# Two-layer trunk with attention, gated linear recurrence and feed-forward blocks

A Trainium2 kernel in raw Bass, and a series of changes to it. Each change is traced through the code, then its result is given.

The kernel keeps the residual for 512 tokens in SBUF and runs an attention mixer, a feed-forward block, a gated recurrent mixer and a second feed-forward block. Weights arrive as 104 numbered units of 256 columns in a two-slot ring: the Sync engine loads `raw`, the Scalar engine writes `whi`, the Vector engine writes `wlo`, and the Tensor engine multiplies the split operands into PSUM banks and adds one to `unit_done` per unit. The Scalar and Vector engines evacuate the banks and do softmax, normalisation and decay arithmetic, while the Pool engine adds squares and builds level keys. Buffers of different stages share SBUF bytes through `phase`. Every order between engines is an explicit semaphore wait, many of them with targets that depend on a loop index, and `Steps` counts named steps on one semaphore.

## The inputs

The reference program's inputs, by name, type and shape:

~~~text
x: float32 [1, 512, 1024]
norm_gains: float32 [2, 4, 1024]
att_w_in: float32 [1, 1024, 3072]
att_lambda: float32 [1, 4, 64]
att_subln: float32 [1, 128]
att_w_out: float32 [1, 1024, 1024]
rec_w_in: float32 [1, 1024, 4096]
rec_lower_bounds: float32 [1, 1024]
rec_gnorm: float32 [1, 128]
rec_w_out: float32 [1, 1024, 1024]
ffn_w_in: float32 [2, 1024, 5632]
ffn_w_out: float32 [2, 2816, 1024]
~~~

## The kernel

This version passes the check below. Parts that the changes do not touch are left out, as marked.

~~~python
from contextlib import ExitStack
import numpy as np
import concourse.bass as bass
from concourse import mybir
P = 128
F32 = mybir.dt.float32
F32R = mybir.dt.float32r
U8 = mybir.dt.uint8
ALU = mybir.AluOpType
ACT = mybir.ActivationFunctionType
AXX = mybir.AxisListType.X
D = 1024
T = 512
KT = D // P
TT = T // P
HD = 64
SCALE = HD ** -0.5
FFN = 2816
FT = FFN // P
UC = 256
EPS = 1e-6
LAMBDA_INIT = 0.8 - 0.6 * float(np.exp(-0.3 * 0.0))
BIG = 1e30
CH = 128
LEVELS = (64, 32, 16, 8, 4, 2, 1)
NL = len(LEVELS)
EXP_LN = "natural_log_exp_and_others"
ATT_IN = 0
ATT_OUT = ATT_IN + 12
FFN_IN = (ATT_OUT + 4, ATT_OUT + 4 + 22 + 12 + 16 + 4)
FFN_OUT = (FFN_IN[0] + 22, FFN_IN[1] + 22)
REC_IN = FFN_OUT[0] + 12
REC_OUT = REC_IN + 16
UNITS = FFN_OUT[1] + 12
C_GAIN, C_SUB, C_GN, C_LB, C_ALL = 0, 64, 65, 66, 74
class Steps:
    def __init__(self, sem, names):
        self.sem, self.names, self.k = sem, names, 0
        self.at = {n: k + 1 for k, n in enumerate(names)}
        assert len(self.at) == len(names)
    def wait(self, eng, name, i=0):
        eng.wait_ge(self.sem, i * len(self.names) + self.at[name])
    def done(self, ins, name):
        assert self.names[self.k % len(self.names)] == name, (name, self.names[self.k % len(self.names)])
        self.k += 1
        ins.then_inc(self.sem, 1)
def trunk(nc, x, norm_gains, att_w_in, att_lambda, att_subln, att_w_out, rec_w_in,
          rec_lower_bounds, rec_gnorm, rec_w_out, ffn_w_in, ffn_w_out,
          cos_t, sin_t, mask_a, mask_b, ident_in, level_masks, out):
    with ExitStack() as ctx:
        def sb(name, shape, dt=F32):
            return ctx.enter_context(nc.sbuf_tensor(name, shape, dt))
        def sem(name):
            return ctx.enter_context(nc.semaphore(name))
        def phase(*items):
            with ExitStack() as e:
                return [e.enter_context(nc.sbuf_tensor(n, s, d)) for n, s, d in items]
        bank = [ctx.enter_context(nc.psum_tensor(f"bank{i}", [P, T], F32)) for i in range(8)]
        xres = sb("xres", [P, KT, T])
        act_hi = sb("act_hi", [P, KT, T], F32R)
        (act_lo,) = phase(("act_lo", [P, KT, T], F32R))
        mix_ffn = sb("mix_ffn", [P, KT, T])
        raw = sb("raw", [P, 2, 8, UC])
        whi = sb("whi", [P, 2, 8, UC], F32R)
        wlo = sb("wlo", [P, 2, 8, UC], F32R)
        ident = sb("ident", [P, P])
        ones = sb("ones", [P, P])
        eps_col = sb("eps_col", [P, 1])
        one_col = sb("one_col", [P, 1])
        pad = sb("pad", [P, 8])
        cols = sb("cols", [P, C_ALL])
        rB = sb("rB", [P, T])
        rM = sb("rM", [P, T])
        rT = sb("rT", [P, TT])
        ln_tmp = sb("ln_tmp", [P, T])
        lnT_tmp = sb("lnT_tmp", [P, TT])
        sq_ring = sb("sq_ring", [P, 2, T])
        xsq = sb("xsq", [P, T])
        (msq,) = (sb("msq", [P, T]),)
# ... lines 80 to 107 left out
        gate, og = phase(
            ("_rv", [P, TT, D], F32), ("_rm", [P, NL, P], U8), ("_rz", [P, 2 * T], F32),
            ("_lb", [P, 5, 8], F32), ("_ro", [P, TT, D], F32), ("gate", [P, 2, TT, UC], F32),
            ("og", [P, 2, TT, UC], F32))[-2:]
        raw_in = [sem("raw_in0"), sem("raw_in1")]
        w_hi = sem("w_hi")
        w_lo = sem("w_lo")
        unit_done = sem("unit_done")
        x_in_sem = [sem(f"x_in{t}") for t in range(TT)]
        rmask_ready = sem("rmask_ready")
        ident_in_sem, small_in, rope_in, masks_in, rmask_in = (
            sem("ident_in"), sem("small_in"), sem("rope_in"), sem("masks_in"), sem("rmask_in"))
        setup = sem("setup")
        colsT, colsR = sem("colsT"), sem("colsR")
        lam_v, lam_a, lam_t = sem("lam_v"), sem("lam_a"), sem("lam_t")
        xT_done = sem("xT_done")
        x_new = sem("x_new")
        x_hi, x_lo = sem("x_hi"), sem("x_lo")
        x_sq, x_acc = sem("x_sq"), sem("x_acc")
# ... lines 127 to 151 left out
        def weight_rows(w, k0, nk, col):
            return w.rearrange("(k p) n -> p k n", p=P)[:, k0:k0 + nk, bass.ds(col, UC)]
        def load(sp, pair, slot, src):
            if not (isinstance(pair, int) and pair == 0):
                sp.wait_ge(w_lo, pair * 2 + (slot - 1))
            nk = src.shape[1]
            sp.dma_start(raw[:, slot, 0:nk, :], src).then_inc(raw_in[slot], 16)
# ... lines 159 to 165 left out
        def split_hi(act, pair, slot, halves=False):
            if isinstance(pair, int) and pair * 2 + slot >= UNITS:
                return
            if not (isinstance(pair, int) and pair == 0):
                act.wait_ge(unit_done, pair * 2 + (slot - 1))
            act.wait_ge(raw_in[slot], pair * 16 + 16)
            nc.scalar.activation(of_unit(whi, slot, halves), of_unit(raw, slot, halves), ACT.Copy).then_inc(w_hi, 1)
        def split_lo(dve, pair, slot, halves=False):
            if isinstance(pair, int) and pair * 2 + slot >= UNITS:
                return
            dve.wait_ge(w_hi, pair * 2 + slot + 1)
            nc.vector.tensor_tensor(of_unit(wlo, slot, halves), of_unit(raw, slot, halves),
                                    fview(of_unit(whi, slot, halves)), ALU.subtract).then_inc(w_lo, 1)
        def unit_features(pe, pair, slot, nk, hi, lo, banks, k0=0, first=True, last=True,
# ... lines 180 to 183 left out
            for k in range(nk):
                if ready is not None:
                    pe.wait_ge(ready[0], ready[1] + k0 + k + 1)
                for m in range(2):
# ... lines 188 to 194 left out
                    mm = nc.tensor.matmul(o, pick(wlo), hi[:, k0 + k, :], start=False,
                                          stop=last and k == nk - 1)
            mm.then_inc(unit_done, 1)
        def unit_tokens(pe, pair, slot, banks, ready=None, free=None):
            pe.wait_ge(w_lo, pair * 2 + slot + 1)
            if free is not None:
                pe.wait_ge(*free)
            for k in range(KT):
                if ready is not None:
                    pe.wait_ge(ready[0], ready[1] + k + 1)
                for t in range(TT):
# ... lines 206 to 211 left out
                    mm = nc.tensor.matmul(o, a_hi, wlo[:, slot, k, :], start=False,
                                          stop=k == KT - 1, skip_group_check=True)
            mm.then_inc(unit_done, 1)
        def gain(row, c):
            return cols[:, C_GAIN + row * KT + c:C_GAIN + row * KT + c + 1]
        def tile_act(act, b, c):
# ... lines 218 to 221 left out
            dst = xsq[:, :] if c == 0 else sq_ring[:, c % 2, :]
            nc.scalar.activation(dst, xres[:, c, :], ACT.Square).then_inc(x_sq, 1)
        def tile_lo(dve, b, c):
            dve.wait_ge(x_hi, KT * b + c + 1)
            nc.vector.scalar_tensor_tensor(out=act_lo[:, c, :], in0=xres[:, c, :], scalar=gain(2 * b, c),
                                           in1=fview(act_hi[:, c, :]), op0=ALU.mult,
                                           op1=ALU.subtract).then_inc(x_lo, 1)
        def squares_pool(pool, b):
            for c in range(1, KT):
                pool.wait_ge(x_sq, KT * b + c + 1)
                if c > 1:
                    pool.wait_ge(x_acc, 7 * b + c - 1)
                nc.gpsimd.tensor_tensor(xsq[:, :], xsq[:, :], sq_ring[:, c % 2, :], ALU.add).then_inc(x_acc, 1)
# ... lines 235 to 241 left out
        def stat_act(act, b):
            act.wait_ge(stat_mm, b + 1)
            nc.scalar.activation(ln_tmp[:, :], bank[4][:, :], ACT.Ln, scale=1.0 / D, bias=eps_col[:, :])
            nc.scalar.activation(lnT_tmp[:, :], bank[5][:, 0:TT], ACT.Ln, scale=1.0 / D,
                                 bias=eps_col[:, :]).then_inc(stat_ln, 1)
            act.wait_ge(stat_ln, b + 1)
            nc.scalar.activation(rB[:, :], ln_tmp[:, :], ACT.Exp, scale=-0.5)
            nc.scalar.activation(rT[:, :], lnT_tmp[:, :], ACT.Exp, scale=-0.5).then_inc(r_ready, 1)
        def mixer_evac_act(act, b, mix, unit, tile, banks):
            act.wait_ge(unit_done, unit + 1)
            for m in range(2):
                if not (isinstance(tile, int) and tile == 0):
# ... lines 254 to 257 left out
        def mixer_zero_dve(dve, b):
            if b > 1:
                dve.wait_ge(m_mm, b - 1)
            nc.vector.memset(msq[:, :], 0.0).then_inc(m_acc, 1)
        def mixer_sum_dve(dve, b, tile):
            for m in range(2):
                dve.wait_ge(m_evac, tile + (KT * (b - 1) + m + 1))
                dve.wait_ge(m_acc, tile + (9 * (b - 1) + m + 1))
                nc.vector.tensor_tensor(msq[:, :], msq[:, :], sq_ring[:, m, :], ALU.add).then_inc(m_acc, 1)
        def post_pe(pe, b):
            pe.wait_ge(m_acc, 9 * b)
            nc.tensor.matmul(bank[4][:, :], ones[:, :], msq[:, :], start=True, stop=True).then_inc(m_mm, 1)
        def post_act(act, b):
            act.wait_ge(m_mm, b)
            nc.scalar.activation(ln_tmp[:, :], bank[4][:, :], ACT.Ln, scale=1.0 / D,
                                 bias=eps_col[:, :]).then_inc(m_ln, 1)
# ... lines 274 to 292 left out
        def _(sp):
            for t in range(TT):
                sp.dma_start(x_in[:, t, :], x[0, t * P:(t + 1) * P, :]).then_inc(x_in_sem[t], 16)
            w = att_w_in[0]
            for pair, (a, b) in enumerate(((0, 512), (256, 768), (1536, 2048), (1792, 2304),
                                           (1024, 1280), (2560, 2816))):
                load(sp, pair, 0, weight_rows(w, 0, KT, a))
                load(sp, pair, 1, weight_rows(w, 0, KT, b))
            load(sp, ATT_OUT // 2, 0, weight_rows(att_w_out[0], 0, KT, 0))
            load(sp, ATT_OUT // 2, 1, weight_rows(att_w_out[0], 0, KT, UC))
            def stage(r, pair):
                for half in range(2):
                    sp.dma_start(
                        qk_st[32 * half:32 * half + 32, r % 2, :, :],
                        rope[32 * r:32 * r + 32, bass.ds(pair, 1), :, half, :]
                        .rearrange("p a q t -> p (a q) t")).then_inc(qk_in[r % 2], 16)
            sp.wait_ge(rope_out, 16)
            stage(0, 0)
            stage(1, 0)
            with sp.Fori(0, 2) as g:
                for n, r in enumerate((2, 3, 0, 1)):
                    sp.wait_ge(sc_done, g * 16 + 4 * (n + 1))
                    stage(r, g + (1 if n >= 2 else 0))
            for h in range(10, 16):
                sp.wait_ge(bsc_done, 8 * ((h - 10) // 2) + 7 + h % 2)
                stage(h % 4, h // 4)
            load(sp, ATT_OUT // 2 + 1, 0, weight_rows(att_w_out[0], 0, KT, 2 * UC))
            load(sp, ATT_OUT // 2 + 1, 1, weight_rows(att_w_out[0], 0, KT, 3 * UC))
            for layer in range(2):
                w1, w2 = ffn_w_in[layer], ffn_w_out[layer]
                with sp.Fori(0, FFN // UC) as i:
                    load(sp, i + FFN_IN[layer] // 2, 0, weight_rows(w1, 0, KT, i * UC))
                    load(sp, i + FFN_IN[layer] // 2, 1, weight_rows(w1, 0, KT, i * UC + FFN))
                with sp.Fori(0, 2) as i:
                    for v in range(6):
                        m, kc = divmod(v, 3)
                        load(sp, i * 3 + (FFN_OUT[layer] // 2 + v // 2), v % 2,
                             weight_rows(w2, 8 * kc, min(8, FT - 8 * kc), i * (2 * UC) + m * UC))
                if layer == 0:
                    w = rec_w_in[0]
                    with sp.Fori(0, 2) as i:
                        for s in range(2):
                            load(sp, i + REC_IN // 2, s, weight_rows(w, 0, KT, i * (2 * UC) + (2 * D + s * UC)))
                    sp.wait_ge(m_mm, 2)
                    sp.dma_start(qb_sb[:, :, :].rearrange("p a t -> p (a t)")[:, 0:NL * P], level_masks).then_inc(rmask_in, 16)
                    with sp.Fori(0, 4) as i:
                        for s in range(2):
                            load(sp, i + (REC_IN // 2 + 2), s, weight_rows(w, 0, KT, i * UC + s * D))
                    with sp.Fori(0, 2) as i:
                        for s in range(2):
                            load(sp, i + (REC_IN // 2 + 6), s, weight_rows(w, 0, KT, i * (2 * UC) + (3 * D + s * UC)))
                    with sp.Fori(0, 2) as i:
                        for s in range(2):
                            load(sp, i + REC_OUT // 2, s, weight_rows(rec_w_out[0], 0, KT, i * (2 * UC) + s * UC))
            for half in range(2):
                sp.wait_ge(y_copied, 4 * half + 4)
                cs = slice(half * T, half * T + T)
                sp.dma_start(out[0].rearrange("(a p) d -> p a d", p=P)[:, :, cs], y_out[:, :, cs]).then_inc(y_out_sem, 16)
            sp.wait_ge(y_out_sem, 32)
        H_STEPS_T = ["keT0", "keT1", "diag0", "diag1"] + [f"lev{l}_{a}" for l in range(NL) for a in range(2)] \
            + ["u0", "u1", "o0", "o1"]
        H_STEPS_S = ["diag0", "diag1"] + [f"lev{l}_{a}" for l in range(NL) for a in range(2)]
        EV = ["qgate", "forget", "key", "scan", "dke", "d0", "qb", "ke", "d1", "mq0", "d2", "mq1", "d3",
              "mq2", "mq3", "d4", "d5", "mq4", "d6", "mq5", "mq6"]
        EA = ["qe", "ql", "qs", "fe", "fl", "fs", "g", "eb", "ebl", "eke"] \
# ... lines 358 to 367 left out
        FV = ["g0", "g1", "u0", "h0", "u1", "h1", "lo0", "lo1"]
        FA = ["s0", "s1", "hi0", "hi1"]
# ... lines 370 to 378 left out
        def _(pe):
# ... lines 380 to 434 left out
            def o_transposes(slot, b):
                for i in range(TT):
                    last = tr(bank[b][:, i * P:(i + 1) * P], o_st[:, slot, i, :], ident[:, :])
                last.then_inc(oT_done, 1)
            pe.wait_ge(v_evac, 4)
            with pe.Fori(0, 2) as g:
                for n in range(16 + 3):
# ... lines 442 to 529 left out
            def qf_pair(j):
                for s in range(2):
                    unit_features(pe, j + (REC_IN // 2 + 2), s, KT, act_hi, act_lo, 2 * s,
                                  free=(rv_evac, 3 + s) if isinstance(j, int) else (s_qf, j * 2 + (s - 1)))
            def heads(j):
                for a in range(2):
                    ev.wait(pe, "ke", j)
                    for c in range(3):
                        last = tr(bank[4 + a][:, c * P:(c + 1) * P], ke_sb[:, a, c * P:(c + 1) * P], ident[:, :])
                    ht.done(last, f"keT{a}")
                for a in range(2):
                    for c in range(TT):
                        cs = slice(c * P, (c + 1) * P)
                        last = mm(bank[6 + a][:, cs], k_sb[:, a, cs], q_sb[:, a, cs], start=True, stop=True)
                    ht.done(last, f"diag{a}")
                for l in range(NL):
                    for a in range(2):
                        if a == 0:
                            ev.wait(pe, f"mq{l}", j)
                            ep.wait(pe, f"mk{l}", j)
                        hs.wait(pe, f"diag{a}" if l == 0 else f"lev{l - 1}_{a}", j)
                        for c in range(TT):
                            m = m_sb[:, l % 4, a, c * P:(c + 1) * P]
                            last = mm(bank[6 + a][:, c * P:(c + 1) * P], m, m, start=True, stop=True)
                        ht.done(last, f"lev{l}_{a}")
                for a in range(2):
                    hk.wait(pe, f"keT{a}", j)
                    for c in range(3):
                        last = mm(bank[4 + a][:, c * P:(c + 1) * P], keT[:, a, c, :],
                                  rv[:, c, bass.ds(j * UC + a * P, P)], start=True, stop=True)
                    ht.done(last, f"u{a}")
                for a in range(2):
                    hs.wait(pe, f"lev{NL - 1}_{a}", j)
                    ho.wait(pe, f"s3_{a}", j)
                    for c in range(TT):
                        cs = slice(c * P, (c + 1) * P)
                        last = mm(bank[6 + a][:, cs], att[:, a, cs], rv[:, c, bass.ds(j * UC + a * P, P)],
                                  start=True, stop=c == 0)
                        if c:
                            last = mm(bank[6 + a][:, cs], qb_sb[:, a, cs], state[:, a, c - 1, :],
                                      start=False, stop=True)
                    ht.done(last, f"o{a}")
                hk.wait(pe, "osq1", j)
            def gates(u, free):
                unit_tokens(pe, REC_IN // 2 + 6 + u // 2, u % 2, 2 * (u % 2), free=free)
# ... lines 575 to 602 left out
        def _(pool):
            g = nc.gpsimd
            g.memset(ones[:, :], 1.0)
            g.memset(eps_col[:, :], EPS)
            g.memset(one_col[:, :], 1.0).then_inc(setup, 1)
            squares_pool(pool, 0)
            def rope_add(p):
                for s in range(2):
                    dst = rope[:, bass.ds(p, 1), s, :, :].rearrange("p a h t -> p (a h) t")
                    pool.wait_ge(rope_mul, p * 2 + (s + 1))
                    g.tensor_tensor(dst[:, 0, :], rtmp[:, s, 0, :], rtmp[:, s, 1, :], ALU.subtract).then_inc(rope_out, 1)
                    g.tensor_tensor(dst[:, 1, :], rtmp[:, s, 2, :], rtmp[:, s, 3, :], ALU.add).then_inc(rope_out, 1)
            with pool.Fori(0, 4) as p:
                rope_add(p)
            squares_pool(pool, 1)
            pool.wait_ge(m_mm, 2)
            g.memset(rzero[:, :], 1.0).then_inc(setup, 1)
            pool.wait_ge(setup, 2)
            g.memset(rzero[:, :].rearrange("p (c t) -> p c t", t=CH)[:, :, 0:1], 0.0).then_inc(setup, 1)
            squares_pool(pool, 2)
            def level_keys(j):
                for l, L in enumerate(LEVELS):
                    ea.wait(pool, f"es{l}", j)
                    if l >= 4:
                        ht.wait(pool, f"lev{l - 4}_1", j)
                    elif not isinstance(j, int):
                        ht.wait(pool, f"lev{l + 4 if l < 3 else 3}_1", j - 1)
                    v = lambda ap: ap.rearrange("p a t -> p (a t)").rearrange("p (b h t) -> p b h t", h=2, t=L)[:, :, 0, :]
                    ep.done(g.tensor_tensor(v(m_sb[:, l % 4]), v(e_sb[:, l % 2]), v(k_sb[:, :, :]), ALU.mult), f"mk{l}")
            level_keys(0)
            with pool.Fori(1, 4) as j:
                level_keys(j)
            squares_pool(pool, 3)
        @block.scalar
        def _(act):
            A = nc.scalar.activation
# ... lines 639 to 646 left out
            act.dma_start(sinr[:, :], sin_t).then_inc(rope_in, 16)
            act.dma_start(mskA[:, :], mask_a).then_inc(masks_in, 16)
            act.dma_start(mskB[:, :], mask_b).then_inc(masks_in, 16)
            act.wait_ge(colsT, 1)
            A(cols[:, :], bank[7][:, 0:C_ALL], ACT.Copy).then_inc(colsR, 1)
# ... lines 652 to 657 left out
            A(lam_s[0:1, 2:4], lam_s[0:1, 0:2], ACT.Exp).then_inc(lam_a, 1)
            split_hi(act, 0, 1, True)
            stat_act(act, 0)
            split_hi(act, 1, 0, True)
            with act.Fori(1, 3) as p:
                split_hi(act, p, 1, True)
                split_hi(act, p + 1, 0, True)
            split_hi(act, 3, 1, True)
            split_hi(act, 4, 0)
            def tokens_evac(u, unit, dst, base, count, stat):
                act.wait_ge(r_ready, stat + 1)
                act.wait_ge(unit_done, unit + 1)
                for t in range(TT):
                    last = A(dst[:, t, base:base + UC], bank[2 * (u % 2) + t // 2][:, (t % 2) * UC:(t % 2 + 1) * UC],
                             ACT.Copy, scale=rT[:, t:t + 1])
                last.then_inc(count, 1)
            for u in range(4):
                pair = 4 + u // 2
                if u % 2 == 0:
                    split_hi(act, pair, 1)
                tokens_evac(u, 8 + u, vtok, u * UC, v_evac, 0)
                if u % 2 == 0:
                    split_hi(act, pair + 1, 0)
            def a_exp(g, n):
                r, i = divmod(n, 4)
                act.wait_ge(neg_done, g * 16 + (n + 1))
                if n >= 4:
                    act.wait_ge(pT_done, g * 16 + (n - 3))
                A(prob[:, n % 4, 0:(i + 1) * P], negs[:, n % 2, 0:(i + 1) * P], ACT.Exp, scale=-1.0,
                  bias=nmax[:, r, i:i + 1], accum_out=rsum[:, r, i:i + 1]).then_inc(p_done, 1)
            def a_pT(g, n):
                i = n % 4
                act.wait_ge(pT_done, g * 16 + (n + 1))
                if n >= 2:
                    act.wait_ge(pv_done, g * 16 + (n - 1))
                A(probT[:, n % 2, 0:(i + 1) * P], bank[2 + n % 2][:, 0:(i + 1) * P], ACT.Copy).then_inc(pT_act, 1)
            def o_hi(c, b, count, scale=1.0):
                act.wait_ge(oT_done, count)
                A(act_hi[:, bass.ds(c, 1), :].rearrange("p a t -> p (a t)"), bank[b][:, :], ACT.Copy,
                  scale=scale).then_inc(oa_hi, 1)
# ... lines 698 to 726 left out
            with act.Fori(0, 2) as g:
# ... lines 728 to 734 left out
                for q in range(2):
                    o_hi(g * 2 + (4 + q), 4 + q, g * 2 + (5 + q), scale=lam_s[:, 6:7])
            def out_projection(base, b, mix):
                for u in range(4):
                    if u % 2 == 0:
# ... lines 740 to 782 left out
            ffn(0)
            for u in range(4):
                pair = REC_IN // 2 + u // 2
                if u % 2 == 0:
                    split_hi(act, pair, 1)
                if u == 0:
                    stat_act(act, 2)
                    act.wait_ge(lb_v, 1)
                    A(lb[:, 1, :], lb[:, 0, :], ACT.Exp).then_inc(lb_a, 1)
                tokens_evac(u, REC_IN + u, rv, u * UC, rv_evac, 2)
                if u % 2 == 0:
                    split_hi(act, pair + 1, 0)
            flat = lambda ap: ap.rearrange("p a t -> p (a t)")
            blocks = lambda ap, L: flat(ap).rearrange("p (b h t) -> p b h t", h=2, t=L)
            def level_exps(j, ls):
                for l in ls:
                    ev.wait(act, f"d{l}", j)
                    for x, h, sgn in (("et", 1, 1.0), ("es", 0, -1.0)):
                        v = blocks(e_sb[:, l % 2], LEVELS[l])[:, :, h, :]
                        ea.done(A(v, v, ACT.Exp, scale=sgn), f"{x}{l}")
            def gates_and_decays(j):
                for x, src, e, s in (("q", q_sb, 0, 1), ("f", k_sb, 1, 2)):
# ... lines 805 to 810 left out
                    ea.done(A(v, v, ACT.Exp, scale=-1.0), f"{x}s")
                ev.wait(act, "key", j)
                ea.done(A(flat(e_sb[:, 1]), flat(e_sb[:, 1]), ACT.Ln), "g")
                ev.wait(act, "scan", j)
                ea.done(A(flat(qb_sb[:, :, :]), flat(b_sb[:, :, :]), ACT.Exp), "eb")
                ea.done(A(ebl[:, :, :], b_sb[:, :, :].rearrange("p a (c t) -> p a c t", t=CH)[:, :, :, CH - 1], ACT.Exp), "ebl")
                ev.wait(act, "dke", j)
                ea.done(A(flat(ke_sb[:, :, :]), flat(ke_sb[:, :, :]), ACT.Exp, scale=-1.0), "eke")
                level_exps(j, range(4))
            def heads(j):
                for a in range(2):
                    ht.wait(act, f"keT{a}", j)
                    hk.done(A(keT[:, a, :, :].rearrange("p c t -> p (c t)"), bank[4 + a][:, 0:3 * P], ACT.Copy), f"keT{a}")
                level_exps(j, range(4, NL))
                for a in range(2):
                    ht.wait(act, f"o{a}", j)
                    v = bank[6 + a][:, :].rearrange("p (c t) -> p c t", c=TT)
                    hk.done(A(ro[:, :, bass.ds(j * UC + a * P, P)], v, ACT.Copy), f"ocopy{a}")
                    if a:
                        ho.wait(act, "ss0", j)
                    elif not isinstance(j, int):
                        pass
                    hk.done(A(r_sq[:, :], bank[6 + a][:, :], ACT.Square), f"osq{a}")
# ... lines 834 to 848 left out
            def gate_silu(u):
                act.wait_ge(unit_done, REC_IN + 12 + u + 1)
                if u >= 2:
                    act.wait_ge(g_mul, 8 * (u - 1))
# ... lines 853 to 866 left out
            ffn(1)
            for c in range(KT):
                act.wait_ge(yT_done, c + 1)
                b = (0, 1, 2, 3, 5, 6, 7, 4)[c]
                A(y_out[:, :, c * P:(c + 1) * P], bank[b][:, :].rearrange("p (a f) -> p a f", a=TT), ACT.Copy).then_inc(y_copied, 1)
        @block.vector
        def _(dve):
            V = nc.vector
            TTo, STT, TS = V.tensor_tensor, V.scalar_tensor_tensor, V.tensor_scalar
            turn = [0]
            def waited(dve):
                turn[0] += 1
                k = turn[0] % 8
                V.memset(pad[:, k:k + 1], 0.0)
            dve.wait_ge(small_in, 16 * 5)
            TTo(lam_in[0:1, 0, :], lam_in[0:1, 0, :], lam_in[0:1, 1, :], ALU.mult)
            TTo(lam_in[0:1, 2, :], lam_in[0:1, 2, :], lam_in[0:1, 3, :], ALU.mult).then_inc(lam_v, 1)
            dve.wait_ge(lam_v, 1)
            V.tensor_reduce(lam_s[0:1, 0:2], lam_in[0:1, :, :].rearrange("p (a b) d -> p a b d", b=2)[:, :, 0, :],
                            axis=AXX, op=ALU.add).then_inc(lam_v, 1)
            for c in range(KT + 1):
                if c < KT:
                    dve.wait_ge(xT_done, c + 1)
# ... lines 890 to 899 left out
            dve.wait_ge(colsR, 1)
            TS(lam_s[:, 6:7], cols[:, C_SUB:C_SUB + 1], 1.0 - LAMBDA_INIT, None, ALU.mult).then_inc(lam_v, 1)
            split_lo(dve, 0, 1, True)
            dve.wait_ge(r_ready, 1)
            dve.wait_ge(rope_in, 32)
            TTo(cosr[:, :], cosr[:, :], rB[:, :], ALU.mult)
            TTo(sinr[:, :], sinr[:, :], rB[:, :], ALU.mult).then_inc(rope_tab, 1)
            dve.wait_ge(rope_tab, 1)
            def rotate(p, next_qk=True):
                for s in range(2):
                    if s == 1:
                        split_lo(dve, p + 1, 0, next_qk)
                    dve.wait_ge(unit_done, p * 2 + (s + 1))
                    if not (isinstance(p, int) and p == 0):
                        dve.wait_ge(rope_out, p * 4 + (2 * s - 2))
# ... lines 915 to 925 left out
            split_lo(dve, 5, 1)
            split_lo(dve, 6, 0)
            def scores_out(n_slot, b, msk, i, stat, count):
                N = (i + 1) * P
                V.tensor_tensor_reduce(out=negs[:, n_slot, 0:N], in0=bank[b][:, 0:N], in1=msk[:, T - N:T],
                                       scale=-SCALE, scalar=3e38, op0=ALU.add, op1=ALU.min,
                                       accum_out=stat).then_inc(count, 1)
            def a_neg(g, n):
                r, i = divmod(n, 4)
                dve.wait_ge(sc_done, g * 16 + (n + 1))
                if n >= 2:
                    dve.wait_ge(p_done, g * 16 + (n - 1))
                waited(dve)
                scores_out(n % 2, n % 2, mskA, i, nmax[:, r, i:i + 1], neg_done)
            def a_pT(g, n):
                dve.wait_ge(pT_done, g * 16 + (n + 1))
                dve.wait_ge(pv_done, g * 16 + (n - 1))
                V.tensor_copy(probT[:, n % 2, :], bank[2 + n % 2][:, :]).then_inc(pT_dve, 1)
            def a_out(g, r):
                dve.wait_ge(p_done, g * 16 + 4 * (r + 1))
                V.reciprocal(rinv[:, r, :], rsum[:, r, :]).then_inc(rinv_done, 1)
                dve.wait_ge(rinv_done, g * 4 + (r + 1))
                dve.wait_ge(pv_done, g * 16 + 4 * (r + 1))
                TTo(o_st[:, r // 2, :, HD * (r % 2):HD * (r % 2 + 1)],
                    bank[4 + r % 2][:, 0:TT * HD].rearrange("p (i d) -> p i d", i=TT),
                    rinv[:, r, :].unsqueeze(2).to_broadcast([P, TT, HD]), ALU.mult).then_inc(o_done, 1)
            def o_lo(c, b, count, scale=1.0):
                dve.wait_ge(oa_hi, count)
                dst, hi = (t[:, bass.ds(c, 1), :].rearrange("p a t -> p (a t)") for t in (act_lo, act_hi))
                STT(out=dst, in0=bank[b][:, :], scalar=scale, in1=fview(hi), op0=ALU.mult,
                    op1=ALU.subtract).then_inc(oa_lo, 1)
            dve.wait_ge(masks_in, 32)
            dve.wait_ge(rope_out, 16)
            with dve.Fori(0, 2) as g:
                for n in range(16 + 5):
                    if n < 16:
                        a_neg(g, n)
                    if n >= 2 and n < 18 and (n - 2) % 4 == 3:
                        a_pT(g, n - 2)
                    if n >= 5 and (n - 5) % 4 == 3:
                        a_out(g, (n - 5) // 4)
                for h in range(2):
                    o_lo(g * 2 + h, 6 + h, g * 2 + (h + 1))
            def b_neg(g, n):
                q, i = divmod(n, 4)
                for s in range(2):
                    dve.wait_ge(bsc_done, g * 16 + (2 * n + s + 1))
                    if n >= 2:
                        dve.wait_ge(bp_done, g * 16 + (2 * (n - 2) + s + 1))
                    k = 2 * (n % 2) + s
                    waited(dve)
                    scores_out(k, k, mskB, i, nmax[:, 2 * q + s, i:i + 1], bneg_done)
            def b_weights(g, n):
                q, i = divmod(n, 4)
                N = (i + 1) * P
                r0, r1 = rinv[:, 2 * q, i:i + 1], rinv[:, 2 * q + 1, i:i + 1]
                p0, p1 = prob[:, 2 * (n % 2), 0:N], prob[:, 2 * (n % 2) + 1, 0:N]
                dve.wait_ge(bp_done, g * 16 + (2 * n + 2))
                bw.done(V.reciprocal(rinv[:, 2 * q:2 * q + 2, i], rsum[:, 2 * q:2 * q + 2, i]), "rinv")
                bw.wait(dve, "rinv", g * 8 + n)
                bw.done(TTo(r1, r1, lam_s[:, 5:6], ALU.mult), "lrinv")
                bw.wait(dve, "lrinv", g * 8 + n)
                bw.done(TS(p1, p1, r1, None, ALU.mult), "scaled")
                bw.wait(dve, "scaled", g * 8 + n)
                bw.done(STT(out=p0, in0=p0, scalar=r0, in1=p1, op0=ALU.mult, op1=ALU.subtract), "w")
# ... lines 991 to 998 left out
            with dve.Fori(0, 2) as g:
# ... lines 1000 to 1006 left out
                for q in range(2):
                    o_lo(g * 2 + (4 + q), 4 + q, g * 2 + (5 + q), scale=lam_s[:, 6:7])
            def out_projection(base, b, mix):
                mixer_zero_dve(dve, b)
                for u in range(4):
# ... lines 1012 to 1016 left out
            def ffn(layer):
# ... lines 1018 to 1020 left out
                def pair(i):
                    split_lo(dve, i + base, 1)
                    if isinstance(i, int):
                        dve.wait_ge(r_ready, b + 1)
                    dve.wait_ge(unit_done, i * 2 + (FFN_IN[layer] + 1))
                    for m in range(2):
                        if not isinstance(i, int):
                            fv.wait(dve, f"lo{m}", i - 1)
                        fv.done(TTo(f_g[:, m, :], bank[m][:, :], rB[:, :], ALU.mult), f"g{m}")
                    split_lo(dve, i + (base + 1), 0)
                    dve.wait_ge(unit_done, i * 2 + (FFN_IN[layer] + 2))
                    for m in range(2):
                        if m:
# ... lines 1034 to 1077 left out
            TS(lb[:, 4, :], lb[:, 3, :], -1.0, 1.0, ALU.mult, ALU.add).then_inc(lb_v, 1)
            split_lo(dve, REC_IN // 2 + 1, 0)
            split_lo(dve, REC_IN // 2 + 1, 1)
            split_lo(dve, REC_IN // 2 + 2, 0)
            flat = lambda ap: ap.rearrange("p a t -> p (a t)")
            blocks = lambda ap, L: flat(ap).rearrange("p (b h t) -> p b h t", h=2, t=L)
            chunks = lambda ap: flat(ap).rearrange("p (c t) -> p c t", t=CH)
            def qf_evac(j):
                for s, dst in ((0, q_sb), (1, k_sb)):
                    dve.wait_ge(unit_done, j * 2 + (REC_IN + 4 + s + 1))
                    for a in range(2):
                        last = TTo(dst[:, a, :], bank[2 * s + a][:, :], rB[:, :], ALU.mult)
                    last.then_inc(s_qf, 1)
            def diff(j, l):
                L = LEVELS[l]
                if l >= 2:
                    ev.wait(dve, f"mq{l - 2}", j)
                    ep.wait(dve, f"mk{l - 2}", j)
                else:
                    ev.wait(dve, "scan", j)
                v = flat(b_sb[:, :, :]).rearrange("p (b t) -> p b t", t=2 * L)
                ev.done(TTo(flat(e_sb[:, l % 2]).rearrange("p (b t) -> p b t", t=2 * L), v,
                            v[:, :, L - 1:L].to_broadcast([P, 2 * T // (2 * L), 2 * L]), ALU.subtract), f"d{l}")
            def queries(j, l):
                ea.wait(dve, f"et{l}", j)
                if l >= 4:
                    ht.wait(dve, f"lev{l - 4}_1", j)
                v = lambda ap: blocks(ap, LEVELS[l])[:, :, 1, :]
                ev.done(TTo(v(m_sb[:, l % 4]), v(e_sb[:, l % 2]), v(q_sb[:, :, :]), ALU.mult), f"mq{l}")
            def gates_and_decays(j):
# ... lines 1108 to 1114 left out
                ev.done(last, "forget")
                ev.wait(dve, "forget", j)
                ev.done(TS(flat(k_sb[:, :, :]), flat(e_sb[:, 1]), -1.0, 1.0, ALU.mult, ALU.add), "key")
                ea.wait(dve, "g", j)
                dve.wait_ge(setup, 3)
                ev.done(V.tensor_tensor_scan(flat(b_sb[:, :, :]), rzero[:, :], flat(e_sb[:, 1]), 0.0,
                                             ALU.mult, ALU.add), "scan")
                ev.wait(dve, "scan", j)
                ev.done(TTo(chunks(ke_sb[:, :, :]), chunks(b_sb[:, :, :]),
                            chunks(b_sb[:, :, :])[:, :, CH - 1:CH].to_broadcast([P, 2 * TT, CH]), ALU.subtract), "dke")
# ... lines 1125 to 1128 left out
                ev.done(TTo(flat(ke_sb[:, :, :]), flat(ke_sb[:, :, :]), flat(k_sb[:, :, :]), ALU.mult), "ke")
                diff(j, 1)
                queries(j, 0)
                diff(j, 2)
                queries(j, 1)
                diff(j, 3)
                queries(j, 2)
                queries(j, 3)
            def select(j, name, l, a):
                ht.wait(dve, name, j)
                v = lambda ap: ap.rearrange("p (c t) -> p c t", t=CH)
                if l is None:
                    hs.done(TTo(v(att[:, a, :]), v(bank[6 + a][:, :]),
                                ident[:, :].unsqueeze(1).to_broadcast([P, TT, P]), ALU.mult), name)
                else:
                    hs.wait(dve, f"diag{a}" if l == 0 else f"lev{l - 1}_{a}", j)
                    if not isinstance(j, int):
                        waited(dve)
                    hs.done(V.copy_predicated(v(att[:, a, :]), rmask[:, l, :].unsqueeze(1).to_broadcast([P, TT, P]),
                                              v(bank[6 + a][:, :])), name)
            def heads(j, then):
                lev = lambda l: [select(j, f"lev{l}_{a}", l, a) for a in range(2)]
                for a in range(2):
                    select(j, f"diag{a}", None, a)
                diff(j, 4)
                lev(0)
                diff(j, 5)
                queries(j, 4)
                lev(1)
                diff(j, 6)
                queries(j, 5)
                lev(2)
                queries(j, 6)
                lev(3)
                if then is not None:
                    ev.wait(dve, "mq6", j)
                    ep.wait(dve, "mk6", j)
                    qf_evac(then)
                for l in (4, 5, 6):
                    lev(l)
                for a in range(2):
                    ht.wait(dve, f"u{a}", j)
                    for c in range(1, 4):
                        u = bank[4 + a][:, (c - 1) * P:c * P]
                        if c == 1:
                            ho.done(V.tensor_copy(state[:, a, 0, :], u), f"s1_{a}")
                        else:
                            ho.wait(dve, f"s{c - 1}_{a}", j)
                            ho.done(STT(out=state[:, a, c - 1, :], in0=state[:, a, c - 2, :],
                                        scalar=ebl[:, a, c - 1:c], in1=u, op0=ALU.mult, op1=ALU.add), f"s{c}_{a}")
                for a in range(2):
                    hk.wait(dve, f"osq{a}", j)
                    ho.done(V.tensor_reduce(r_rs[:, 0, bass.ds(j * 2 + a, 1), :].rearrange("p a c -> p (a c)"),
                                            r_sq[:, :].rearrange("p (c v) -> p c v", c=TT), axis=AXX, op=ALU.add), f"ss{a}")
            dve.wait_ge(rmask_in, 16)
            V.tensor_copy(rmask[:, :, :], flat(qb_sb[:, :, :])[:, 0:NL * P].rearrange("p (l t) -> p l t", l=NL)).then_inc(rmask_ready, 1)
            dve.wait_ge(rmask_ready, 1)
            split_lo(dve, qf, 1)
            qf_evac(0)
            split_lo(dve, qf + 1, 0)
            with dve.Fori(1, 4) as j:
                split_lo(dve, j + qf, 1)
                gates_and_decays(j - 1)
                split_lo(dve, j + (qf + 1), 0)
                heads(j - 1, j)
            split_lo(dve, qf + 4, 1)
# ... lines 1195 to 1208 left out
            def gated_lo(c):
                dve.wait_ge(gT_hi, c + 1)
                STT(out=act_lo[:, c, :], in0=bank[4 + c % 2][:, :], scalar=cols[:, C_GN:C_GN + 1],
                    in1=fview(act_hi[:, c, :]), op0=ALU.mult, op1=ALU.subtract).then_inc(gT_lo, 1)
# ... lines 1213 to 1224 left out
def constants():
# ... lines 1226 to 1228 left out
    cos, sin = (np.tile(f(ang).astype(np.float32), (P // half, 1)) for f in (np.cos, np.sin))
    rel = (T - P) + np.arange(P)[:, None] - np.arange(T)[None, :]
    causal = rel >= 0
    held = sum(((rel <= w) & (rel % d == 0) & causal).astype(np.int64) for w, d in ((128, 1), (512, 4), (2048, 16)))
    mask_a = np.where(held > 0, np.log(np.maximum(held, 1)) / SCALE, -BIG).astype(np.float32)
    mask_b = np.where(causal, 0.0, -BIG).astype(np.float32)
    s, t = np.arange(P)[:, None], np.arange(P)[None, :]
    levels = np.stack([(s // (2 * L) == t // (2 * L)) & (s % (2 * L) < L) & (t % (2 * L) >= L) for L in LEVELS], 1)
    return dict(cos_t=cos, sin_t=sin, mask_a=mask_a, mask_b=mask_b, ident_in=np.eye(P, dtype=np.float32),
                level_masks=levels.reshape(P, NL * P).astype(np.float32))
_INS = ["x", "norm_gains", "att_w_in", "att_lambda", "att_subln", "att_w_out", "rec_w_in",
        "rec_lower_bounds", "rec_gnorm", "rec_w_out", "ffn_w_in", "ffn_w_out"]
def kernel(**inputs):
    import concourse.bacc as bacc
    from concourse.bass_utils import run_bass_kernel_spmd
    nc = bacc.Bacc("TRN2", target_bir_lowering=False, num_devices=1)
    given = {n: np.ascontiguousarray(inputs[n]) for n in _INS} | constants()
    arrays, args = {}, []
    for name, a in given.items():
        arrays[f"in_{name}"] = a
        args.append(nc.dram_tensor(f"in_{name}", a.shape, mybir.dt.from_np(a.dtype), kind="ExternalInput").ap())
    args.append(nc.dram_tensor("out_0", (1, T, D), F32, kind="ExternalOutput").ap())
    trunk(nc, *args)
    return run_bass_kernel_spmd(nc, [arrays], core_ids=[0]).results[0]["out_0"]
~~~

## The check

Each version is built for the chip and then run in the instruction-level simulator with its race detector on. The run must end, and the outputs must be finite and agree with the reference within bounds. A version can fail by a data race (a PSUM bank conflict among them), a semaphore race, a deadlock, NaN or inf, wrong values, a read of memory that it has not written, or a refusal by the build. The simulator fills memory that was never written with NaN and refuses most reads of bytes that still belong to an earlier tile.

## Change 1, to the kernel above

~~~diff
--- before.py
+++ after.py
@@ -67,7 +67,6 @@
         ones = sb("ones", [P, P])
         eps_col = sb("eps_col", [P, 1])
         one_col = sb("one_col", [P, 1])
-        pad = sb("pad", [P, 8])
         cols = sb("cols", [P, C_ALL])
         rB = sb("rB", [P, T])
         rM = sb("rM", [P, T])
@@ -114,7 +113,6 @@
         w_lo = sem("w_lo")
         unit_done = sem("unit_done")
         x_in_sem = [sem(f"x_in{t}") for t in range(TT)]
-        rmask_ready = sem("rmask_ready")
         ident_in_sem, small_in, rope_in, masks_in, rmask_in = (
             sem("ident_in"), sem("small_in"), sem("rope_in"), sem("masks_in"), sem("rmask_in"))
         setup = sem("setup")
@@ -334,7 +332,7 @@
                         for s in range(2):
                             load(sp, i + REC_IN // 2, s, weight_rows(w, 0, KT, i * (2 * UC) + (2 * D + s * UC)))
                     sp.wait_ge(m_mm, 2)
-                    sp.dma_start(qb_sb[:, :, :].rearrange("p a t -> p (a t)")[:, 0:NL * P], level_masks).then_inc(rmask_in, 16)
+                    sp.dma_start(rmask[:, :, :], level_masks).then_inc(rmask_in, 16)
                     with sp.Fori(0, 4) as i:
                         for s in range(2):
                             load(sp, i + (REC_IN // 2 + 2), s, weight_rows(w, 0, KT, i * UC + s * D))
@@ -873,11 +871,6 @@
         def _(dve):
             V = nc.vector
             TTo, STT, TS = V.tensor_tensor, V.scalar_tensor_tensor, V.tensor_scalar
-            turn = [0]
-            def waited(dve):
-                turn[0] += 1
-                k = turn[0] % 8
-                V.memset(pad[:, k:k + 1], 0.0)
             dve.wait_ge(small_in, 16 * 5)
             TTo(lam_in[0:1, 0, :], lam_in[0:1, 0, :], lam_in[0:1, 1, :], ALU.mult)
             TTo(lam_in[0:1, 2, :], lam_in[0:1, 2, :], lam_in[0:1, 3, :], ALU.mult).then_inc(lam_v, 1)
@@ -935,7 +928,9 @@
                 dve.wait_ge(sc_done, g * 16 + (n + 1))
                 if n >= 2:
                     dve.wait_ge(p_done, g * 16 + (n - 1))
-                waited(dve)
+                else:
+                    dve.wait_ge(masks_in, 32)
+                dve.wait_ge(masks_in, 32)
                 scores_out(n % 2, n % 2, mskA, i, nmax[:, r, i:i + 1], neg_done)
             def a_pT(g, n):
                 dve.wait_ge(pT_done, g * 16 + (n + 1))
@@ -954,7 +949,6 @@
                 dst, hi = (t[:, bass.ds(c, 1), :].rearrange("p a t -> p (a t)") for t in (act_lo, act_hi))
                 STT(out=dst, in0=bank[b][:, :], scalar=scale, in1=fview(hi), op0=ALU.mult,
                     op1=ALU.subtract).then_inc(oa_lo, 1)
-            dve.wait_ge(masks_in, 32)
             dve.wait_ge(rope_out, 16)
             with dve.Fori(0, 2) as g:
                 for n in range(16 + 5):
@@ -969,11 +963,11 @@
             def b_neg(g, n):
                 q, i = divmod(n, 4)
                 for s in range(2):
+                    dve.wait_ge(masks_in, 32)
                     dve.wait_ge(bsc_done, g * 16 + (2 * n + s + 1))
                     if n >= 2:
                         dve.wait_ge(bp_done, g * 16 + (2 * (n - 2) + s + 1))
                     k = 2 * (n % 2) + s
-                    waited(dve)
                     scores_out(k, k, mskB, i, nmax[:, 2 * q + s, i:i + 1], bneg_done)
             def b_weights(g, n):
                 q, i = divmod(n, 4)
@@ -1135,6 +1129,8 @@
                 queries(j, 2)
                 queries(j, 3)
             def select(j, name, l, a):
+                if l is not None:
+                    dve.wait_ge(rmask_in, 16)
                 ht.wait(dve, name, j)
                 v = lambda ap: ap.rearrange("p (c t) -> p c t", t=CH)
                 if l is None:
@@ -1142,8 +1138,6 @@
                                 ident[:, :].unsqueeze(1).to_broadcast([P, TT, P]), ALU.mult), name)
                 else:
                     hs.wait(dve, f"diag{a}" if l == 0 else f"lev{l - 1}_{a}", j)
-                    if not isinstance(j, int):
-                        waited(dve)
                     hs.done(V.copy_predicated(v(att[:, a, :]), rmask[:, l, :].unsqueeze(1).to_broadcast([P, TT, P]),
                                               v(bank[6 + a][:, :])), name)
             def heads(j, then):
@@ -1180,9 +1174,6 @@
                     hk.wait(dve, f"osq{a}", j)
                     ho.done(V.tensor_reduce(r_rs[:, 0, bass.ds(j * 2 + a, 1), :].rearrange("p a c -> p (a c)"),
                                             r_sq[:, :].rearrange("p (c v) -> p c v", c=TT), axis=AXX, op=ALU.add), f"ss{a}")
-            dve.wait_ge(rmask_in, 16)
-            V.tensor_copy(rmask[:, :, :], flat(qb_sb[:, :, :])[:, 0:NL * P].rearrange("p (l t) -> p l t", l=NL)).then_inc(rmask_ready, 1)
-            dve.wait_ge(rmask_ready, 1)
             split_lo(dve, qf, 1)
             qf_evac(0)
             split_lo(dve, qf + 1, 0)
@@ -1235,7 +1226,7 @@
     s, t = np.arange(P)[:, None], np.arange(P)[None, :]
     levels = np.stack([(s // (2 * L) == t // (2 * L)) & (s % (2 * L) < L) & (t % (2 * L) >= L) for L in LEVELS], 1)
     return dict(cos_t=cos, sin_t=sin, mask_a=mask_a, mask_b=mask_b, ident_in=np.eye(P, dtype=np.float32),
-                level_masks=levels.reshape(P, NL * P).astype(np.float32))
+                level_masks=levels.astype(np.uint8))
 _INS = ["x", "norm_gains", "att_w_in", "att_lambda", "att_subln", "att_w_out", "rec_w_in",
         "rec_lower_bounds", "rec_gnorm", "rec_w_out", "ffn_w_in", "ffn_w_out"]
 def kernel(**inputs):
~~~

The change drops `waited` and its `pad` memsets, loads `level_masks` as uint8 straight into `rmask` instead of casting a copy staged in `qb_sb`, and rearranges the `masks_in` and `rmask_in` waits. Two things are to be checked: whether `scores_out` and `copy_predicated` are held by every wait before them without the memset, and whether `rmask`'s bytes are free of earlier users once `m_mm` reaches 2.

`waited` issued one `V.memset(pad[:, k:k + 1], 0.0)` without `then_inc`, so it signalled nothing. In `b_neg` the waits on `masks_in`, `bsc_done` and `bp_done` stand ahead of `scores_out`; in `select` the waits on `rmask_in`, `ht` and `hs` stand ahead of `copy_predicated`. The Trainium skill's PSUM page makes the Vector queue strict FIFO, so each instruction starts behind all its waits.

`phase` closes its `ExitStack`, so `rmask` can share bytes with attention and feed-forward buffers. `post_pe(pe, 2)` waits for `m_acc` 18, two mixers of one memset and eight sums. The last sum needs `m_evac` 16, and evacuation waits on `unit_done`; matmuls complete in program order (skill, TensorE page), so output units 38 to 49 have finished reading. Pool starts `g.memset(rzero[:, :], 1.0)`, in the same phase, at the same `m_mm` count.

`levels` is 128 by 7 by 128 in uint8, the shape and dtype of `rmask`, so the Sync DMA casts nothing. Its full 16 on `rmask_in` precedes every masked `select`.

Verdict: it passes the check.

Result: the version passed the check.

## Change 2, on top of change 1

~~~diff
--- before.py
+++ after.py
@@ -963,10 +963,10 @@
             def b_neg(g, n):
                 q, i = divmod(n, 4)
                 for s in range(2):
-                    dve.wait_ge(masks_in, 32)
                     dve.wait_ge(bsc_done, g * 16 + (2 * n + s + 1))
                     if n >= 2:
                         dve.wait_ge(bp_done, g * 16 + (2 * (n - 2) + s + 1))
+                    dve.wait_ge(masks_in, 32)
                     k = 2 * (n % 2) + s
                     scores_out(k, k, mskB, i, nmax[:, 2 * q + s, i:i + 1], bneg_done)
             def b_weights(g, n):
@@ -1078,7 +1078,7 @@
             chunks = lambda ap: flat(ap).rearrange("p (c t) -> p c t", t=CH)
             def qf_evac(j):
                 for s, dst in ((0, q_sb), (1, k_sb)):
-                    dve.wait_ge(unit_done, j * 2 + (REC_IN + 4 + s + 1))
+                    dve.wait_ge(unit_done, j * 2 + (REC_IN + 8 + s + 1))
                     for a in range(2):
                         last = TTo(dst[:, a, :], bank[2 * s + a][:, :], rB[:, :], ALU.mult)
                     last.then_inc(s_qf, 1)
@@ -1155,7 +1155,6 @@
                 queries(j, 6)
                 lev(3)
                 if then is not None:
-                    ev.wait(dve, "mq6", j)
                     ep.wait(dve, "mk6", j)
                     qf_evac(then)
                 for l in (4, 5, 6):
@@ -1174,6 +1173,7 @@
                     hk.wait(dve, f"osq{a}", j)
                     ho.done(V.tensor_reduce(r_rs[:, 0, bass.ds(j * 2 + a, 1), :].rearrange("p a c -> p (a c)"),
                                             r_sq[:, :].rearrange("p (c v) -> p c v", c=TT), axis=AXX, op=ALU.add), f"ss{a}")
+            dve.wait_ge(rmask_in, 16)
             split_lo(dve, qf, 1)
             qf_evac(0)
             split_lo(dve, qf + 1, 0)
~~~

The change reorders `b_neg`'s waits, raises the `unit_done` offset in `qf_evac` from 4 to 8, drops the `mq6` wait before `qf_evac(then)`, and adds an `rmask_in` wait. Two things are to be checked: whether `queries(j, 6)` has finished reading `q_sb` before `qf_evac(then)` overwrites it, and whether `unit_done` can reach `qf_evac`'s target before `s_qf` is incremented.

`queries(j, 6)` reads `q_sb` and signals `mq6`; `qf_evac(then)` writes `q_sb`, also on the Vector engine. With `ev.wait(dve, "mq6", j)` gone, `ep.wait(dve, "mk6", j)` still covers Pool's read of `k_sb`, and the `q_sb` pair is left to Vector queue order. That pair first occurs in `heads(j - 1, j)` inside `with dve.Fori(1, 4) as j:`, which stands behind `qf_evac(0)`.

`REC_IN` is 50, so `qf_evac(0)` at `s` = 0 now waits for `unit_done` of 50 + 8 + 0 + 1 = 59. Each unit ends in one `mm.then_inc(unit_done, 1)`, so 59 needs units 0 to 58. `qf_pair(0)` is units 54 and 55 and brings the count to 56.

Unit 56 is `qf_pair(1)` at `s` = 0, with `free` equal to `s_qf` at 1 * 2 - 1 = 1. The increment of `s_qf` sits in `qf_evac`, behind the wait for 59, and `split_lo(dve, qf + 1, 0)`, which makes unit 56's low weights, follows `qf_evac(0)`. The Tensor engine waits for Vector at 56, Vector waits for the Tensor engine at 59, and neither moves.

Verdict: it deadlocks.

Result: the version deadlocked.

~~~text
DeadlockException: Deadlock detected!
simulate(): machine quiescent with 15 timeline(s) still parked — deadlock:
  Core 0: DVE waits for PE, PE waits for DVE.
  The program has branches, so an instruction said to be still to come may never run.
  Core 0: DVE is stuck at I-7219 (TensorTensor, kernel.py:1083): unit_done (Sem104) is 56 and must be >= 59. PE I-3097 (Matmult, kernel.py:
~~~

## Change 3, to the kernel above

~~~diff
--- before.py
+++ after.py
@@ -972,8 +972,8 @@
                     dve.wait_ge(bsc_done, g * 16 + (2 * n + s + 1))
                     if n >= 2:
                         dve.wait_ge(bp_done, g * 16 + (2 * (n - 2) + s + 1))
+                    dve.wait_ge(masks_in, 32)
                     k = 2 * (n % 2) + s
-                    waited(dve)
                     scores_out(k, k, mskB, i, nmax[:, 2 * q + s, i:i + 1], bneg_done)
             def b_weights(g, n):
                 q, i = divmod(n, 4)
@@ -1084,7 +1084,7 @@
             chunks = lambda ap: flat(ap).rearrange("p (c t) -> p c t", t=CH)
             def qf_evac(j):
                 for s, dst in ((0, q_sb), (1, k_sb)):
-                    dve.wait_ge(unit_done, j * 2 + (REC_IN + 4 + s + 1))
+                    dve.wait_ge(unit_done, j * 2 + (REC_IN + 8 + s + 1))
                     for a in range(2):
                         last = TTo(dst[:, a, :], bank[2 * s + a][:, :], rB[:, :], ALU.mult)
                     last.then_inc(s_qf, 1)
~~~

The change replaces the `waited` call in `b_neg` with a wait on `masks_in` and raises the `unit_done` offset in `qf_evac` from 4 to 8. Two things are to be checked: whether the tensor engine can bring `unit_done` to `qf_evac`'s target while `qf_pair` waits on `s_qf`, and whether `scores_out` in `b_neg` is held by all its waits without the memset.

`qf_pair(j)` issues two units, numbered 54 + 2j and 55 + 2j, since `REC_IN` is 50 and its pair is `j + (REC_IN // 2 + 2)`. Each adds one to `unit_done` on its last matmul, so `qf_pair(0)` leaves the count at 56. The next unit, 56, carries `free=(s_qf, 1)`, and its low weights come from `split_lo(dve, qf + 1, 0)`.

On the Vector engine `qf_evac(0)` stands ahead of that `split_lo`. With the offset at 8 its first wait is 0 * 2 + 50 + 8 + 0 + 1 = 59. The two `TTo` products and `last.then_inc(s_qf, 1)` come after the wait, so `s_qf` is still 0. Vector needs units 56, 57 and 58; the Tensor engine needs `s_qf` 1 and a split that Vector has not reached. The circle is closed.

In `b_neg`, `dve.wait_ge(masks_in, 32)` repeats a wait already made before the first attention loop, and `bsc_done` and `bp_done` still precede `scores_out` on the strict FIFO Vector queue. That place holds; the kernel stops later, at `qf_evac(0)`.

Verdict: it deadlocks.

Result: the version deadlocked.

~~~text
DeadlockException: Deadlock detected!
simulate(): machine quiescent with 15 timeline(s) still parked — deadlock:
  Core 0: DVE waits for PE, PE waits for DVE.
  The program has branches, so an instruction said to be still to come may never run.
  Core 0: DVE is stuck at I-7220 (TensorTensor, kernel.py:1089): unit_done (Sem104) is 56 and must be >= 59. PE I-3097 (Matmult, kernel.py:
~~~

## Change 4, on top of change 1

~~~diff
--- before.py
+++ after.py
@@ -925,12 +925,10 @@
                                        accum_out=stat).then_inc(count, 1)
             def a_neg(g, n):
                 r, i = divmod(n, 4)
+                dve.wait_ge(masks_in, 32)
                 dve.wait_ge(sc_done, g * 16 + (n + 1))
                 if n >= 2:
                     dve.wait_ge(p_done, g * 16 + (n - 1))
-                else:
-                    dve.wait_ge(masks_in, 32)
-                dve.wait_ge(masks_in, 32)
                 scores_out(n % 2, n % 2, mskA, i, nmax[:, r, i:i + 1], neg_done)
             def a_pT(g, n):
                 dve.wait_ge(pT_done, g * 16 + (n + 1))
~~~

The change gives `a_neg` a single `masks_in` wait, placed ahead of its `sc_done` and `p_done` waits, in place of those that followed them. Two things are to be checked: whether `scores_out` may directly follow a wait whose target depends on `g`, and whether `mskA` has landed and the `negs` slot is free before each `scores_out`.

For `n` of 2 or more, `scores_out` now comes straight after `dve.wait_ge(p_done, g * 16 + (n - 1))`. The vector engine's `a_pT` has the same form: `dve.wait_ge(pv_done, g * 16 + (n - 1))` and then `V.tensor_copy`. The Trainium skill's PSUM page gives VectorE a strict FIFO queue, so a wait holds whatever is issued behind it, with a target computed from `g` as with a constant one.

`mskA` and `mskB` each come by one `act.dma_start` that adds 16 to `masks_in`, so 32 means that both have landed in full. That wait is in every `a_neg` call ahead of its `scores_out`, and the count stays at 32 for both trips of `g`.

`a_neg` writes `negs` slot `n % 2`. `p_done` at `g * 16 + (n - 1)` means that `a_exp` for `n - 2` has read the slot. For `n` of 0 and 1 in the second trip, `a_out(0, 3)`, issued at `n` = 20 of the first, has already waited for `p_done` 16, all sixteen exponentials. In the first trip `n` of 0 and 1 follow no exponential, so reads and writes of the two slots are ordered in every case.

Verdict: it passes the check.

Result: the version passed the check.
